# A change to a kernel

A Trainium2 kernel in Tile. Each change is traced through the code before it is run; then its result is given, and at the end why.

## The inputs

From the reference program:

~~~python
D_MODEL = 1024
BATCH = 1
SEQ = 256
DEPTH = 4
N_MIXERS = 3
N_GDN = (DEPTH + 2) // 3
N_SB = (DEPTH + 1) // 3
N_DSA = DEPTH // 3
D_FF = 2816
NORM_EPS = 1e-6
ROPE_THETA = 500000.0
Q_BLOCK = 128
GDN_HEADS = 8
GDN_HEAD_DIM = 128
GDN_DIM = GDN_HEADS * GDN_HEAD_DIM
GDN_CONV = 4
GDN_CHUNK = 64
GDN_IN = 4 * GDN_DIM + 2 * GDN_HEADS
SB_HEADS = 8
SB_HEAD_DIM = 128
SB_DIM = SB_HEADS * SB_HEAD_DIM
DSA_HEADS = 8
DSA_Q_RANK = 384
DSA_KV_RANK = 256
DSA_ROPE_DIM = 32
DSA_NOPE_DIM = 96
DSA_QK_DIM = DSA_ROPE_DIM + DSA_NOPE_DIM
DSA_V_DIM = 128
DSA_IDX_HEADS = 8
DSA_IDX_DIM = 64
DSA_TOPK_MAX = 256
DSA_IN = DSA_Q_RANK + DSA_KV_RANK + DSA_ROPE_DIM + DSA_IDX_DIM + DSA_IDX_HEADS
DEPTH_2 = 2
GLA_HEADS = 4
GLA_DK = 128
GLA_DV = 128
GLA_QK = GLA_HEADS * GLA_DK
GLA_V = GLA_HEADS * GLA_DV
GLA_GATE_RANK = 16
GLA_GATE_NORM = 16.0
GLA_CHUNK = 64
GMLP_GROUPS = 4
GMLP_GROUP_CH = 128
GMLP_WIDTH = GMLP_GROUPS * GMLP_GROUP_CH
GMLP_CHUNK = 128
MOBA_HEADS = 4
MOBA_HD = 128
def setup_inputs(seed=0):
    out = dict(first_inputs(seed))
    for name, value in second_inputs(seed + 1).items():
        if name != "x":
            out[name + "_2"] = value
    return out
def setup_inputs(seed=0):
    import zlib
    import numpy as np
    out = dict(_drawn_inputs(seed))
    spreads = {}
    factors = {'dsa_cq_norm': 3.186,
     'dsa_ckv_norm': 8.0,
     'dsa_kidx_norm': 3.281,
     'b_gate_2': 7.629,
     'gla_norm_w_2': 26.928,
     'gmlp_ln_g_2': 52.31,
     'gmlp_ln_b_2': 50.008,
     'gmlp_b_s_2': 2.996}
    for name, (base, spread) in spreads.items():
        noise = np.random.default_rng([zlib.crc32(name.encode()), seed]).standard_normal(out[name].shape)
        drawn = base * np.exp(spread * noise) if base else spread * noise
        out[name] = jnp.asarray(drawn.astype(out[name].dtype))
    for name, factor in factors.items():
        out[name] = (out[name] * factor).astype(out[name].dtype)
    return out
~~~

## The kernel

This version passes the check below. Parts that the changes do not touch are left out, as marked.

~~~python
from collections import deque
from contextlib import ExitStack, contextmanager
import numpy as np
import concourse.bacc as bacc
import concourse.bass as bass
import concourse.tile as tile
from concourse import mybir
from concourse.bass_utils import run_bass_kernel_spmd
from concourse.masks import make_identity
F32 = mybir.dt.float32
F32R = mybir.dt.float32r
I32 = mybir.dt.int32
# ... lines 13 to 15 left out
P = 128
S = 256
D = 1024
NK = D // P
# ... lines 20 to 26 stand in the diff
ALPHA = 4**0.25
def pack(a):
    k, n = a.shape
    return a.reshape(k // P, P, n).transpose(1, 0, 2).reshape(P, -1)
def cols(v):
    return v.reshape(-1, P).T
class Params:
    def __init__(self):
        self.parts, self.at, self.n = [], {}, 0
    def add(self, name, a):
        assert a.shape[0] == P and a.ndim == 2
        self.parts.append(a)
        self.at[name] = (self.n, a.shape[1])
        self.n += a.shape[1]
# ... lines 41 to 50 left out
def rows(v):
    return np.broadcast_to(v.reshape(1, -1), (P, v.size))
def padded(w):
    return np.concatenate([w, np.zeros((w.shape[0], P - w.shape[1]), w.dtype)], axis=1)
def gdn_blocks(w, wo):
    z = lambda c: [pack(w[:512, c : c + 512]), pack(w[512:, c : c + 512])]
# ... lines 57 to 65 stand in the diff
        for t in (2, 0, 1):
            c = t * 1024 + g * 512
            out += [pack(w[:512, c : c + 512]), pack(w[512:, c : c + 512])]
# ... lines 69 to 89 left out
    f1, f2 = i["w_ff1_2"][l], i["w_ff2_2"][l]
# ... lines 91 to 117 left out
def layout(i, stages):
    blocks = []
# ... lines 120 to 128 stand in the diff
        if st[0] == "s":
            l = int(st[1])
            blocks += second_blocks(i, l)
# ... lines 132 to 134 left out
            small[f"{st}_gup"] = np.concatenate([i["w_gate_up_2"][l], i["b_gate_2"][l][None]], axis=0)
            for n in ("gmlp_ln_g", "gmlp_ln_b", "ln1_g", "ln1_b", "ln2_g", "ln2_b"):
                small[f"{st}_{n}"] = i[n + "_2"][l].reshape(1, -1)
# ... lines 138 to 146 stand in the diff
                prm.add(f"{st}_conv", i["gdn_conv"][j].reshape(4, 24, P).transpose(2, 1, 0).reshape(P, 96))
                prm.add(f"{st}_al", rows(i["gdn_a_log"][j]))
                prm.add(f"{st}_dt", rows(i["gdn_dt_bias"][j]))
# ... lines 150 to 152 left out
            else:
                n = ["w_in", "w_uq", "w_qidx", "w_uk", "w_uv", "w_out"]
                blocks += dsa_blocks(*[i["dsa_" + z][j] for z in n])
# ... lines 156 to 162 stand in the diff
        self.t = [b.t(2, S, dt=F32R) for _ in range(n // 2)] + [b.t(S, dt=F32R).unsqueeze(1) for _ in range(n % 2)]
    def __getitem__(self, i):
# ... lines 165 to 185 stand in the diff
    def rank(self, p):
        now, self.tc.cur_priority = self.tc.cur_priority, p
        yield
        self.tc.cur_priority = now
    def behind(self, a, b):
        if b is not None:
            nosync = mybir.DependencyInfo(mybir.DependencyClass.NoSync, mybir.DependencyReason.DATA)
            self.tc.add_manual_dep(a.ins, b.ins.name, nosync, reason="order")
    def uid(self, s):
        self.n += 1
        return f"{s}_{self.n}"
# ... lines 197 to 199 left out
    def sb(self, shape, tag, dt=F32, bufs=4):
        return self.ap.tile(shape, dt, tag=tag, name=self.uid(tag), bufs=bufs)
    def bank(self, tag):
        return self.ps.tile([P, 512], F32, tag=tag, name=self.uid(tag), bufs={"acc": 4}.get(tag, 2))
    def t(self, *shape, dt=F32):
        n = int(np.prod(shape))
        i = self.slots.popleft()
        t = self.ap.tile([P, 512], dt, tag=f"s{i}", name=self.uid(f"s{i}"), bufs=1)[:, :n]
        self.owner[t.tensor.name] = i
        if len(shape) == 1:
            return t
        names = "abc"[: len(shape)]
        return t.rearrange(f"p ({' '.join(names)}) -> p {' '.join(names)}", **dict(zip(names[1:], shape[1:])))
    def ts(self, k, *shape, dt=F32):
        return [self.t(*shape, dt=dt) for _ in range(k)]
    def free(self, *tiles):
        for t in tiles:
            if isinstance(t, (list, tuple)):
                self.free(*t)
            elif isinstance(t, Blocks):
                self.free(*t.t)
            else:
                self.slots.append(self.owner.pop(t.tensor.name))
    def weights(self, a, b):
        nc = self.nc
        w = self.widths[self.cur]
        assert w == a * b, (w, a, b, self.cur)
        self.cur += 1
        st = self.wp.tile([P, 2048], F32, tag="st", name=self.uid("st"), bufs=ST)
# ... lines 229 to 238 stand in the diff
        for i in range(0, a, n):
            m = min(n, a - i) * b
# ... lines 241 to 255 stand in the diff
        return rows
    def w2(self):
        return self.weights(4, 512) + self.weights(4, 512)
    def mm3(self, out, xh, xl, wh, wl, start, stop):
        mm = self.nc.tensor.matmul
        mm(out, xh, wh, start=start, stop=False)
        mm(out, xh, wl, start=False, stop=False)
        mm(out, xl, wh, start=False, stop=stop)
    def rsqrt(self, v, n):
        V = self.nc.vector
        i1 = self.sb([P, n], f"rsi{n}", I32)
        i2 = self.sb([P, n], f"rsj{n}", I32)
        y = self.sb([P, n], f"rsy{n}")
        a = self.sb([P, n], f"rsa{n}")
        V.tensor_scalar(i1, v.bitcast(I32), 1, -1, ALU.logical_shift_right, ALU.bitwise_xor)
        V.tensor_scalar(i2, i1, 0x5F3759E0, None, ALU.add)
        src = i2.bitcast(F32)
        for _ in range(3):
            V.scalar_tensor_tensor(a, src, -0.5, src, ALU.mult, ALU.mult)
            V.tensor_tensor(a, a, v, ALU.mult)
            V.scalar_tensor_tensor(y, a, 1.5, src, ALU.add, ALU.mult)
            src = y
        return y
    def rsqrt1(self, v):
        V = self.nc.vector
# ... lines 281 to 289 left out
        V.tensor_scalar(q, h, 0.375, -1.25, ALU.mult, ALU.add)
# ... lines 291 to 341 stand in the diff
        for t in range(2):
            dg = self.sb([P, P], "dg", bufs=2)
            self.nc.vector.tensor_scalar(dg, self.ident, r[t], None, ALU.mult)
            self.nc.tensor.matmul(ps[:, t * P : t * P + P], self.ones, dg, start=True, stop=True)
        rb = self.t(S)
        self.nc.scalar.copy(rb, ps)
        return rb
    def accumulate(self, acc, pairs, first, last):
        ws = [self.weights(2, 1024) for _ in pairs]
        n = len(pairs)
        order = [(i, a, t, c) for i in range(n) for a in range(2) for t in range(2) for c in range(2)]
        if last:
            self.mark = None
            order = [(i, a, t, c) for t in range(2) for c in range(2) for i in range(n) for a in range(2)]
        for i, a, t, c in order:
            if last and t and self.mark is None:
                self.mark = self.tc.cur_priority
            (hT, lT), (wh, wl) = pairs[i], ws[i][a]
            q = slice(t * P, t * P + P)
# ... lines 361 to 366 stand in the diff
        XH, XL = X
        w = self.w2()
        order = [(k, t) for t in range(2) for k in range(NK)] if first else [(k, t) for k in range(NK) for t in range(2)]
        for i, (k, t) in enumerate(order):
            if i == len(order) // 2:
                self.mid = self.tc.cur_priority
            if first and i == 3:
                self.finish()
            wh, wl = w[k]
            q = slice(t * P, t * P + P)
            self.mm3(banks[t], XH[:, k, q], XL[:, k, q], wh, wl, k == 0, k == NK - 1)
# ... lines 378 to 435 stand in the diff
        w = self.w2()
        banks = [self.bank(tag) for _ in range(2)]
        mm = self.nc.tensor.matmul
        for k, (wh, wl) in enumerate(w):
# ... lines 440 to 460 left out
    def feat2(self, X, w, hp):
        b = self.bank("mm")
        for a in range(2):
            self.proj_feat(*X, w, b[:, a * S : a * S + S], hp * 2 + a)
        return b
    def gdn(self, x, st):
        nc, par = self.nc, self.par
        V, A, G_ = nc.vector, nc.scalar, nc.gpsimd
        mm = nc.tensor.matmul
        tri, low = par("tri"), par("low")
        bc = lambda ap, n: ap.unsqueeze(1).to_broadcast([P, n, ap.shape[-1]])
        last = lambda ap: ap.unsqueeze(2).to_broadcast([P, ap.shape[1], P])
# ... lines 473 to 490 stand in the diff
        A.copy(baT[0:16, :], b[0:16, :S])
        b = self.bank("tr")
# ... lines 493 to 504 left out
        A.activation(e2, e2, AF.Exp, scale=-1.0)
        A.activation(sp, e2, AF.Ln, bias=1.0)
# ... lines 507 to 515 left out
        b = self.bank("tr")
        mm(b[:, 0:16], tri, g, start=True, stop=True)
# ... lines 518 to 524 stand in the diff
            e, gm = self.ts(2, 4, P)
            V.tensor_tensor(gm, bc(low, 4), last(g[:, c, G * 4 : G * 4 + 4]), ALU.mult)
            ps = self.bank("tr")
# ... lines 528 to 549 left out
        at = lambda z, h, c: z[h // 2][:, h % 2, c * P : c * P + P]
# ... lines 551 to 648 left out
        def scan(G):
# ... lines 650 to 698 left out
                mm(hb(ps, h), qk[G, 1][:, h, :], u1[:, h, :], start=True, stop=True)
# ... lines 700 to 706 stand in the diff
            self.free(sq)
            V.tensor_tensor(so, so, rq[:, t], ALU.mult)
            V.tensor_tensor(so, so, rq[:, t], ALU.mult)
            V.tensor_scalar(so, so, 1.0 / P, EPS, ALU.mult, ALU.add)
            V.tensor_tensor(sg, self.rsqrt(so, 4), rq[:, t], ALU.mult)
            z = zs[G][t]
            ps = self.bank("tr")
# ... lines 714 to 750 stand in the diff
        f = lambda z: z.rearrange("p a b -> p (a b)")
        if scale is None:
            nc.scalar.copy(f(hT), ps)
            nc.vector.tensor_tensor(f(lT), ps, f(hT).bitcast(F32), ALU.subtract)
        else:
            nc.scalar.activation(f(hT), ps, AF.Copy, scale=scale)
            nc.vector.scalar_tensor_tensor(f(lT), ps, scale, f(hT).bitcast(F32), ALU.mult, ALU.subtract)
        return hT, lT
    def transpose_pair(self, get):
        ps = self.bank("tr")
        for a in range(2):
            for t in range(2):
                self.nc.tensor.transpose(ps[:, a * S + t * P : a * S + t * P + P], get(a, t), self.ident)
        return ps
    def stick(self, x, st):
# ... lines 766 to 773 stand in the diff
            nc.gpsimd.affine_select(v, v, [[0, 2], [1, P]], ALU.is_gt, 0.0, base=0, channel_multiplier=-1)
# ... lines 775 to 784 stand in the diff
            for scale, dst in ((P**-0.5, q), (1.0, k)):
# ... lines 786 to 789 left out
            for hp in range(2):
                po = self.bank("tr")
                for a in range(2):
# ... lines 793 to 809 left out
                    mm(o[:, P:], v[1][:, h * P : h * P + P], at[:, S:384], start=False, stop=True, skip_group_check=True)
                    self.free(e, sp, at)
# ... lines 812 to 821 stand in the diff
        h = r // 2
# ... lines 823 to 834 left out
        V, A = self.nc.vector, self.nc.scalar
        mm = self.nc.tensor.matmul
        ps = self.bank(tag)[:, 0:384]
# ... lines 838 to 842 left out
        parts = list(enumerate((slice(0, P), slice(P, 384))))
# ... lines 844 to 854 left out
        mm = nc.tensor.matmul
        ps, pt = self.bank(tag)[:, 0:384], self.t(384)
# ... lines 857 to 862 left out
    def halvesT(self, get, n, g):
        nc = self.nc
        H, L = Blocks(self, n), Blocks(self, n)
# ... lines 866 to 873 left out
    def dsa(self, x, st):
        nc, par = self.nc, self.par
# ... lines 876 to 883 stand in the diff
        pr, pk = self.ts(2, 488), self.ts(2, 256)
        for t in range(2):
# ... lines 886 to 900 stand in the diff
        for t in range(2):
            for i, z in enumerate((pr[t][:, 0:384], pk[t], pr[t][:, 416:480])):
                n = z.shape[1]
                junk = self.t(n)
# ... lines 905 to 909 left out
        rq, rkv = ([rn[:, 3 * t + i : 3 * t + i + 1] for t in range(2)] for i in range(2))
# ... lines 911 to 920 left out
        ki = self.t(4, 64).rearrange("p (t a) b -> p t a b", t=2)
# ... lines 922 to 938 left out
        ps = self.bank("tr")[:, :S]
# ... lines 940 to 980 left out
        for G in range(2):
# ... lines 982 to 997 left out
        ps = self.bank("tr")[:, :S]
# ... lines 999 to 1003 left out
        for hp in range(4):
# ... lines 1005 to 1033 left out
        pairs = []
        for hp in range(4):
            po = self.bank("tr")
            p = ready[hp] if hp < 2 else soft(hp, "mm")
            for a in range(2):
                h = slice((hp % 2 * 2 + a) * P, (hp % 2 * 2 + a + 1) * P)
                self.weigh(po[:, a * S : a * S + S], p[a], [v[t][hp // 2][:, h] for t in range(2)], "mm")
# ... lines 1041 to 1050 stand in the diff
        q = self.nc.gpsimd if self.cur else self.nc.sync
        for c in range(0, src.shape[-1], 512):
# ... lines 1053 to 1068 stand in the diff
        self.cmask = self.cp.tile([P, 384], F32, name="cmask")
# ... lines 1070 to 1074 left out
        V = nc.vector
# ... lines 1076 to 1105 left out
    def next(self, t, z):
        self.holds += [[None] * 2 + ["gpsimd"] * 2, [z] * 4][t]
    def deepnorm(self, x, acc, gname, bname):
        nc = self.nc
        V = nc.vector
        g, b = self.row(gname), self.row(bname)
        done = None
# ... lines 1113 to 1162 stand in the diff
        for t in range(2):
# ... lines 1164 to 1170 left out
        E1, E2, E3 = (self.ts(2, 2, S) for _ in range(3))
        bend = self.sb([P, 2, 8], "bend")
        dec = self.sb([P, 4, 4], "dec")
        for hp in range(2):
# ... lines 1175 to 1186 left out
        A.activation(dec.rearrange("p h c -> p (h c)"), f2(bend), AF.Exp)
        self.free(la)
# ... lines 1189 to 1201 stand in the diff
        sg = tokproj(AF.Silu)
        at = self.ts(2, 4, P)
# ... lines 1204 to 1245 left out
        pa = [self.halves(self.transpose_pair(lambda a, t: sg[t][:, (2 * j + a) * P : (2 * j + a + 1) * P]), par(f"{st}_on")) for j in range(2)]
        self.free(sg)
        (lg,), (lb,) = self.row(f"{st}_gmlp_ln_g"), self.row(f"{st}_gmlp_ln_b")
        ws = self.t(4, P)
        nc.gpsimd.dma_start(f2(ws), self.d[f"{st}_ws"])
        nc.gpsimd.affine_select(ws, ws, [[0, 4], [1, P]], ALU.is_ge, 0.0, base=0, channel_multiplier=-1)
# ... lines 1252 to 1254 left out
        for dst in (qT, kT):
            w = self.w2()
            q = self.ts(2, 512)
            for t in range(2):
                b = self.bank("mm")
# ... lines 1260 to 1267 stand in the diff
            self.free(q)
# ... lines 1269 to 1271 left out
        for hp in range(2):
# ... lines 1273 to 1289 left out
        pb = []
        for j in range(2):
# ... lines 1292 to 1300 left out
            pb.append(self.halves(y))
            self.free(y)
# ... lines 1303 to 1308 stand in the diff
            w = [(h[:, a, :], l[:, a, :], *z) for (h, l), rows in zip(pairs, [self.weights(2, 1024) for _ in pairs]) for a, z in enumerate(rows)]
# ... lines 1310 to 1325 left out
        pairs = [self.halves(f2(z)) for z in sums]
        self.free(sums)
        acc = self.accs()
# ... lines 1329 to 1335 stand in the diff
            A.activation(rl, b, AF.Relu)
# ... lines 1337 to 1341 left out
        hh = [square(b) for b in b2]
        for ch in range(8):
            nxt = None
# ... lines 1345 to 1350 left out
            if ch == 0:
                with self.rank(self.mid):
                    prev = [self.halves(self.transpose_pair(lambda a, t: hh[t][:, (2 * j + a) * P : (2 * j + a + 1) * P])) for j in range(2)]
                self.free(hh)
            if ch == 7:
                self.free(*X)
# ... lines 1357 to 1376 stand in the diff
                x = self.ffn(x, st)
            elif st in ("m0", "m3"):
                x = self.gdn(x, st)
            elif st == "m1":
# ... lines 1381 to 1409 stand in the diff
    r = run_bass_kernel_spmd(nc, [arrays], core_ids=[0])
    return r.results[0]["out"].reshape(1, S, D)
~~~

## The check

Each version is built for the chip and then run in the instruction-level simulator with its race detector on. The run must end, and the outputs must be finite and agree with the reference within bounds. A version can fail by a data race, a semaphore race, a deadlock, NaN or inf, wrong values, a read of memory that it has not written, or a refusal by the build. The simulator fills memory that was never written with NaN and refuses most reads of bytes that still belong to an earlier tile. Tile gives a tile its slot at its first write; tiles of one tag take their slots in the order in which the code first writes them, while other ready work may be reordered; a deadlock over slots is found when the kernel is built.

## Change 1, to the kernel above

~~~diff
--- before.py
+++ after.py
@@ -20,7 +20,7 @@
 DFF = 2816
 NCH = DFF // 256
 EPS = 1e-6
-SLOTS = 53
+SLOTS = 57
 ST = 3
 WB = 6
 LN_EPS = 1e-5
@@ -57,9 +57,7 @@
     out = z(3072) + [pack(padded(w[:, 4096:]))]
     for c in (1024, 1536, 2048, 0, 2560, 512, 3584):
         out += z(c)
-    for g in range(2):
-        out += [pack(wo[g * 512 : g * 512 + 512, c * 512 : c * 512 + 512]) for c in range(2)]
-    return out
+    return out + [pack(wo[k * 256 : k * 256 + 256]) for k in range(4)]
 def sb_blocks(w, wo):
     out = []
     for g in range(2):
@@ -120,9 +118,9 @@
     inv = np.float32(1.0) / np.float32(500000.0) ** (np.arange(16, dtype=np.float32) * np.float32(2.0 / 32))
     small = {"inv": inv.astype(np.float32).reshape(1, 16)}
     small |= {"pos": np.ascontiguousarray(i["positions_2"].reshape(2, P).T)}
+    prm, gains = Params(), Params()
     if "final" in stages:
-        small["final_g"] = i["final_norm"].reshape(1, D)
-    prm = Params()
+        gains.add("final", cols(i["final_norm"]))
     constants(prm)
     for st in stages:
         l = int(st[1]) if st[0] in "acm" else 0
@@ -138,9 +136,9 @@
         elif st[0] in "ac":
             n = "ffn1" if st[0] == "a" else "ffn2"
             blocks += ffn_blocks(i[n + "_w_gu"][l], i[n + "_w_down"][l])
-            small[f"{st}_g"] = i[n + "_norm"][l].reshape(1, D)
+            gains.add(st, cols(i[n + "_norm"][l]))
         elif st[0] == "m":
-            small[f"{st}_g"] = i["mix_norm"][l].reshape(1, D)
+            gains.add(st, cols(i["mix_norm"][l]))
             j = l // 3
             if l % 3 == 0:
                 blocks += gdn_blocks(i["gdn_w_in"][j], i["gdn_w_out"][j])
@@ -156,7 +154,7 @@
                 prm.add(f"{st}_cq", cols(i["dsa_cq_norm"][j]))
                 prm.add(f"{st}_ckv", cols(i["dsa_ckv_norm"][j]))
                 prm.add(f"{st}_ki", rows(i["dsa_kidx_norm"][j]))
-    return blocks, prm, small
+    return blocks, prm, gains, small
 class Blocks:
     def __init__(self, b, n):
         self.n = n
@@ -165,21 +163,24 @@
         p, k, s = i
         return self.t[k // 2][p, k % 2, s]
 class Build:
-    def __init__(self, nc, tc, ctx, dram, shapes, prm):
+    def __init__(self, nc, tc, ctx, dram, shapes, prm, gains):
         self.nc, self.tc, self.d = nc, tc, dram
         self.widths, self.cur, self.off = shapes, 0, 0
-        self.prm_at = prm.at
+        self.prm_at, self.gains_at = prm.at, gains.at
         pool = lambda name, **k: ctx.enter_context(tc.tile_pool(name=name, bufs=1, **k))
         self.cp = pool("const")
         self.wp = pool("wst")
         self.ap = pool("act")
         self.ps = pool("ps", space=PSUM)
-        self.n, self.mark, self.split, self.holds, self.aholds = 0, None, None, deque(), deque()
+        self.n, self.mark, self.holds = 0, None, deque()
         self.slots, self.owner = deque(range(SLOTS)), {}
         self.ident = self.cp.tile([P, P], F32, name="ident")
         make_identity(nc, self.ident)
         self.prm = self.cp.tile([P, prm.n], F32, name="prm")
-        self.later = [(6, lambda: nc.sync.dma_start(self.prm, dram["prm"]))]
+        self.gains = self.cp.tile([P, max(gains.n, 1)], F32, name="gains")
+        self.ones = self.cp.tile([P, P], F32, name="ones")
+        nc.vector.memset(self.ones, 1.0)
+        self.loads = deque()
     def exp_ln(self):
         self.tc.keep_in_program_order(self.nc.scalar.preload_act_table_set("natural_log_exp_and_others"))
     @contextmanager
@@ -229,10 +230,9 @@
         src = self.d["w"][self.off : self.off + P * w].rearrange("(p w) -> p w", p=P)
         n = 2 if self.cur <= 2 else 1
         for z in range(0, w, w // n):
-            last = nc.sync.dma_start(st[:, z : z + w // n], src[:, z : z + w // n])
-        for k, load in self.later:
-            if k == self.cur:
-                self.behind(load(), last)
+            nc.sync.dma_start(st[:, z : z + w // n], src[:, z : z + w // n])
+            if self.loads:
+                self.loads.popleft()()
         self.off += P * w
         rows = []
         n = 1024 // b
@@ -241,15 +241,11 @@
             q = slice(i * b, i * b + m)
             h = self.wp.tile([P, 1024], F32R, tag="wh", name=self.uid("wh"), bufs=WB)
             l = self.wp.tile([P, 1024], F32R, tag="wl", name=self.uid("wl"), bufs=WB)
-            hold = self.aholds.popleft() if self.aholds else None
             for o in range(0, m, 512):
-                z = nc.scalar.copy(h[:, o : min(m, o + 512)], st[:, i * b + o : i * b + min(m, o + 512)])
-                self.behind(z, hold)
+                nc.scalar.copy(h[:, o : min(m, o + 512)], st[:, i * b + o : i * b + min(m, o + 512)])
             hold = self.holds.popleft() if self.holds else None
             e = nc.gpsimd if hold == "gpsimd" else nc.vector
             z = e.tensor_tensor(l[:, :m], st[:, q], h[:, :m].bitcast(F32), ALU.subtract)
-            if self.cur == 1:
-                self.split = z
             if hold and hold != "gpsimd":
                 self.behind(z, hold)
             rows += [(h[:, z : z + b], l[:, z : z + b]) for z in range(0, m, b)]
@@ -291,51 +287,49 @@
         V.tensor_scalar(q, q, h, 1.875, ALU.mult, ALU.add)
         V.tensor_scalar(z, y, q, None, ALU.mult)
         return z
-    def rms_r(self, x, t):
+    def split(self, x, g):
+        H, L = Blocks(self, NK), Blocks(self, NK)
+        o = self.gains_at[g][0]
+        for k in range(NK):
+            z, h, gk = x[k // 2][:, k % 2, :], H[:, k, :], self.gains[:, o + k : o + k + 1]
+            self.nc.scalar.activation(h, z, AF.Copy, scale=gk)
+            self.nc.vector.scalar_tensor_tensor(L[:, k, :], z, gk, h.bitcast(F32), ALU.mult, ALU.subtract)
+        return H, L
+    def norm(self, x):
         nc = self.nc
-        ss = self.sb([P, 2], "ss")
-        for c in range(2):
-            junk = self.t(512)
-            nc.scalar.activation(junk, x[:, t, c * 512 : c * 512 + 512], AF.Square, accum_out=ss[:, c : c + 1])
-            self.free(junk)
-        v = self.sb([P, 1], "msq")
-        z = nc.vector.tensor_scalar(v, ss[:, 0:1], ss[:, 1:2], 1.0 / D, ALU.add, ALU.mult)
-        self.behind(z, self.split)
-        nc.vector.tensor_scalar(v, v, EPS, None, ALU.add)
-        return self.rsqrt1(v)
-    def xT(self, x, g):
+        with self.rank(self.mid):
+            sq = self.ts(4, 2, S)
+            for j in range(4):
+                nc.scalar.activation(sq[j], x[j], AF.Square)
+                if j in (1, 2):
+                    nc.gpsimd.tensor_tensor(sq[j], sq[j], sq[j - 1], ALU.add)
+            ps = self.bank("tr")
+            for t in range(2):
+                for i in range(4):
+                    nc.tensor.matmul(ps[:, t : t + 1], sq[2 + i // 2][:, i % 2, t * P : t * P + P], self.ones[:, 0:1], start=t == 0 and i == 0, stop=i == 3, skip_group_check=True)
+            self.free(sq)
+            v = self.sb([P, 2], "msq")
+            nc.vector.tensor_scalar(v, ps[:, 0:2], 1.0 / D, EPS, ALU.mult, ALU.add)
+            y = self.rsqrt(v, 2)
+            r = [y[:, t : t + 1] for t in range(2)]
+            return r, self.along(r)
+    def xT(self, x):
         nc = self.nc
         H, L = Blocks(self, NK), Blocks(self, NK)
-        g = g and self.row(g)
         def part(t):
             for c in range(2):
-                src = x[:, t, c * 512 : c * 512 + 512]
-                if g:
-                    xg = self.t(512)
-                    nc.vector.tensor_tensor(xg, src, g[c], ALU.mult)
-                    src = xg
                 ps = self.bank("tr")
                 for j in range(4):
-                    nc.tensor.transpose(ps[:, j * P : j * P + P], src[:, j * P : j * P + P], self.ident)
+                    nc.tensor.transpose(ps[:, j * P : j * P + P], x[t][c][:, j * P : j * P + P], self.ident)
                 at = lambda z, j: z.t[c * 2 + j][:, :, t * P : t * P + P]
                 p = ps.rearrange("p (a b) -> p a b", a=4)
                 for j in range(2):
-                    za = nc.scalar.copy(at(H, j), p[:, 2 * j : 2 * j + 2, :])
+                    nc.scalar.copy(at(H, j), p[:, 2 * j : 2 * j + 2, :])
                 for j in range(2):
-                    zv = nc.vector.tensor_tensor(at(L, j), p[:, 2 * j : 2 * j + 2, :], at(H, j).bitcast(F32), ALU.subtract)
-                if g:
-                    self.free(xg)
-            return za, zv
-        def finish():
-            part(1)
-            if g:
-                self.free(g)
+                    nc.vector.tensor_tensor(at(L, j), p[:, 2 * j : 2 * j + 2, :], at(H, j).bitcast(F32), ALU.subtract)
+        self.finish = lambda: part(1)
         with self.rank(self.mark or self.tc.cur_priority):
-            za, zv = part(0)
-        if not self.cur:
-            self.aholds += [None] * 1 + [za] * 5
-            self.holds += [None] * 1 + [zv] * 5
-        self.finish = finish
+            part(0)
         return H, L
     def along(self, r):
         ps = self.bank("tr")[:, :S]
@@ -361,6 +355,23 @@
             s = slice(c * 512, c * 512 + 512)
             self.mm3(acc[t][c], hT[:, a, q], lT[:, a, q], wh[:, s], wl[:, s], first and i == 0 and a == 0, last and i == n - 1 and a == 1)
         self.free(*pairs)
+    def accumulateT(self, acc, pairs, first, last):
+        ws = [self.weights(2, 1024) for _ in pairs]
+        mm = self.nc.tensor.matmul
+        rows = [(i, a) for i in range(len(pairs)) for a in range(2)]
+        order = [(*r, j) for r in rows for j in range(4)]
+        if last:
+            order = [(*r, j) for j in range(4) for r in rows]
+        for i, a, j in order:
+            (h, l), (wh, wl) = (z[:, a, :] for z in pairs[i]), ws[i][a]
+            begin, end = first and (i, a) == rows[0], last and (i, a) == rows[-1]
+            for f in range(2):
+                out = acc[j][:, f * S : f * S + S]
+                s = slice((2 * j + f) * P, (2 * j + f + 1) * P)
+                mm(out, wh[:, s], h, start=begin and f == 0, stop=False, skip_group_check=True)
+                mm(out, wh[:, s], l, start=False, stop=False, skip_group_check=True)
+                mm(out, wl[:, s], h, start=False, stop=end, skip_group_check=True)
+        self.free(*pairs)
     def accs(self):
         return [[self.bank("acc") for c in range(2)] for t in range(2)]
     def cols512(self, X, banks, first=False):
@@ -378,58 +389,41 @@
     def ffn(self, x, st):
         nc = self.nc
         V, A = nc.vector, nc.scalar
-        X = self.xT(x, f"{st}_g")
-        acc = self.accs()
+        X = self.split(x, st)
+        acc = [self.bank("acc") for _ in range(4)]
         f = lambda z: z.rearrange("p a b -> p (a b)")
-        gu = [self.bank("mm") for _ in range(2)]
-        r = [None, None]
-        self.cols512(X, gu, True)
-        r[0] = self.rms_r(x, 0)
-        r[1] = self.rms_r(x, 1)
-        hh = self.t(2, S)
-        for t in range(2):
-            sg = self.t(256)
-            A.activation(sg, gu[t][:, :256], AF.Silu, scale=r[t])
-            V.tensor_tensor(hh[:, t, :], gu[t][:, 256:], sg, ALU.mult)
-            self.free(sg)
-        r2, rb = self.sb([P, 2], "r2"), []
-        for t in range(2):
-            V.tensor_scalar(r2[:, t : t + 1], r[t], 0.5, None, ALU.mult)
-        def up():
-            banks = self.feat4(X)
-            if not rb:
-                with self.rank(self.mid):
-                    rb.append(self.along(r))
+        f3 = lambda z: z.rearrange("p (a s) -> p a s", a=2)
+        prev = rb = None
+        for ch in range(NCH):
+            g, u = (f3(b) for b in self.feat4(X))
+            if ch == 0:
+                _, rb = self.norm(x)
+                rbs = rb.unsqueeze(1).to_broadcast([P, 2, S])
             sg, h = self.ts(2, 2, S)
-            g, u = (b.rearrange("p (a s) -> p a s", a=2) for b in banks)
-            V.tensor_tensor(sg, g, rb[0].unsqueeze(1).to_broadcast([P, 2, S]), ALU.mult)
+            V.tensor_tensor(sg, g, rbs, ALU.mult)
             A.activation(sg, sg, AF.Silu)
             V.tensor_tensor(h, u, sg, ALU.mult)
-            pair = self.halves(f(h))
+            nxt = self.halves(f(h))
             self.free(sg, h)
-            return pair
-        for ch in range(NCH):
-            nxt = up() if ch < NCH - 1 else None
-            if ch == 0:
-                with self.rank(self.mid):
-                    prev = self.halves(self.transpose_pair(lambda a, t: hh[:, t, a * P : a * P + P]))
-                    self.free(hh)
-            if ch < NCH - 2:
-                self.accumulate(acc, [prev], ch == 0, False)
-            elif nxt:
-                self.free(*X, rb)
-                self.accumulate(acc, [prev, nxt], False, True)
+            if ch == NCH - 1:
+                self.free(*X)
+                self.accumulateT(acc, [prev, nxt], False, True)
+            elif prev:
+                self.accumulateT(acc, [prev], ch == 1, False)
             prev = nxt
-        for t in range(2):
-            for c in range(2):
-                s = slice(c * 512, c * 512 + 512)
-                V.scalar_tensor_tensor(x[:, t, s], acc[t][c], r2[:, t : t + 1], x[:, t, s], ALU.mult, ALU.add)
+        for j in range(4):
+            y = self.t(2, S)
+            V.scalar_tensor_tensor(y, f3(acc[j]), 0.5, rbs, ALU.mult, ALU.mult)
+            V.tensor_tensor(x[j], x[j], y, ALU.add)
+            self.free(y)
+        self.free(rb)
         return x
-    def residual(self, x, acc):
-        for t in range(2):
-            for c in range(2):
-                s = slice(c * 512, c * 512 + 512)
-                self.nc.vector.tensor_tensor(x[:, t, s], acc[t][c], x[:, t, s], ALU.add)
+    def residual(self, x, pairs):
+        acc = [self.bank("acc") for _ in range(4)]
+        for j in range(2):
+            self.accumulateT(acc, pairs[2 * j : 2 * j + 2], j == 0, j == 1)
+        for j in range(4):
+            self.nc.vector.tensor_tensor(x[j], acc[j].rearrange("p (a s) -> p a s", a=2), x[j], ALU.add)
         return x
     def feat4(self, X, tag="mm"):
         XH, XL = X
@@ -473,18 +467,19 @@
         hv = lambda z: z.rearrange("p (h n) -> p h n", h=4)
         hb = lambda z, h: z[:, h * P : h * P + P]
         units = [(G, c) for G in range(2) for c in range(2)]
-        X = self.xT(x, f"{st}_g")
-        r = [self.rms_r(x, 0), None]
-        def zproj(first=False):
+        X = self.split(x, st)
+        def zproj():
             banks = [self.bank("mm") for _ in range(2)]
+            self.cols512(X, banks)
+            return banks
+        def silu(banks):
             zs = self.ts(2, 512)
-            self.cols512(X, banks, first)
-            if first:
-                r[1] = self.rms_r(x, 1)
             for t in range(2):
                 A.activation(zs[t], banks[t], AF.Silu, scale=r[t])
             return zs
-        zs = [zproj(True), None]
+        banks = zproj()
+        r, rb = self.norm(x)
+        zs = [silu(banks), None]
         b = self.bank("mm")
         self.proj_feat(*X, self.weights(8, P), b[:, :S], 0)
         baT = self.t(S)
@@ -518,7 +513,6 @@
         mm(b[:, 16:32], low, g, start=True, stop=True)
         eg = self.sb([P, 2, 2, 8], "eg")
         A.activation(eg.rearrange("p k t n -> p (k t n)"), b[:, :32], AF.Exp)
-        rb = self.along(r)
         cw = par(f"{st}_conv")
         E = {}
         for G, c in units:
@@ -700,7 +694,7 @@
             V.tensor_tensor(o1, hv(ps), tmp, ALU.add)
             self.free(u0, u1, state, qk[G, 0], qk[G, 1], tmp, q)
             return (o0, o1), rq
-        def gate(G, t, o, rq):
+        def gate(G, t, o, rq, pairs):
             so, sg, sq = self.sb([P, 4], "so"), self.sb([P, 4], "sg"), self.t(4, P)
             A.activation(sq, o[t], AF.Square)
             V.tensor_reduce(so, sq, mybir.AxisListType.X, ALU.add)
@@ -714,37 +708,26 @@
             for h in range(4):
                 V.scalar_tensor_tensor(hb(z, h), o[t][:, h, :], sg[:, h : h + 1], hb(z, h), ALU.mult, ALU.mult)
                 nc.tensor.transpose(hb(ps, h), hb(z, h), self.ident)
-            hT, lT = self.t(4, P, dt=F32R), self.t(4, P, dt=F32R)
             on = par(f"{st}_on")
-            w = lambda z: z.rearrange("p a b -> p (a b)")
-            A.activation(w(hT), ps, AF.Copy, scale=on)
-            V.scalar_tensor_tensor(w(lT), ps, on, w(hT).bitcast(F32), ALU.mult, ALU.subtract)
+            for j, (hT, lT) in enumerate(pairs):
+                p, h, l = hv(ps)[:, 2 * j : 2 * j + 2, :], *(z[:, :, t * P : t * P + P] for z in (hT, lT))
+                A.activation(h, p, AF.Copy, scale=on)
+                V.scalar_tensor_tensor(l, p, on, h.bitcast(F32), ALU.mult, ALU.subtract)
             self.free(z, o[t])
-            return hT, lT
-        def out(pairs):
-            ws = [self.weights(4, 512) for _ in range(2)]
-            for t, (hT, lT) in enumerate(pairs):
-                if t:
-                    self.mark = self.tc.cur_priority
-                for c, w in enumerate(ws):
-                    b = self.bank("mm")
-                    for h in range(4):
-                        self.mm3(b, hT[:, h, :], lT[:, h, :], *w[h], h == 0, h == 3)
-                    s = slice(c * 512, c * 512 + 512)
-                    V.tensor_tensor(x[:, t, s], b, x[:, t, s], ALU.add)
-                self.free(hT, lT)
+        def gates(G, o, rq):
+            pairs = [self.ts(2, 2, S, dt=F32R) for _ in range(2)]
+            for t in range(2):
+                gate(G, t, o, rq, pairs)
+            return pairs
         for G in range(2):
             solve(G)
         a = scan(0)
-        pa = [gate(0, t, *a) for t in range(2)]
+        pairs = gates(0, *a)
         b = scan(1)
         self.free(rb)
-        zs[1] = zproj()
+        zs[1] = silu(zproj())
         self.free(*X)
-        pb = [gate(1, t, *b) for t in range(2)]
-        out(pa)
-        out(pb)
-        return x
+        return self.residual(x, pairs + gates(1, *b))
     def halves(self, ps, scale=None):
         nc = self.nc
         hT, lT = self.ts(2, 2, S, dt=F32R)
@@ -766,8 +749,7 @@
         nc, par = self.nc, self.par
         V, A = nc.vector, nc.scalar
         mm = nc.tensor.matmul
-        X = self.xT(x, f"{st}_g")
-        r = [self.rms_r(x, 0), None]
+        X = self.split(x, st)
         pairs = []
         def strict(z):
             v = z[:, 0:384].rearrange("p (a b) -> p a b", a=3)[:, 0:3:2, :]
@@ -775,10 +757,9 @@
         for G in range(2):
             banks = [self.bank("mm") for _ in range(2)]
             q, k, v = self.ts(2, 2, S), self.ts(2, 2, S), self.ts(2, 512)
-            self.cols512(X, banks, G == 0)
+            self.cols512(X, banks)
             if G == 0:
-                r[1] = self.rms_r(x, 1)
-                rb = self.along(r)
+                r, rb = self.norm(x)
                 self.exp_ln()
             for t in range(2):
                 A.activation(v[t], banks[t], AF.Copy, scale=r[t])
@@ -812,10 +793,7 @@
                 pairs.append(self.halves(po))
             self.free(q, k, v)
         self.free(X, rb)
-        acc = self.accs()
-        for j in range(2):
-            self.accumulate(acc, pairs[2 * j : 2 * j + 2], j == 0, j == 1)
-        return self.residual(x, acc)
+        return self.residual(x, pairs)
     def rope(self, out, z, o, i, r, cos, sin):
         V = self.nc.vector
         g = z.shape[1]
@@ -876,8 +854,7 @@
         V, A = nc.vector, nc.scalar
         mm = nc.tensor.matmul
         f2 = lambda z: z.rearrange("p a b -> p (a b)")
-        X = self.xT(x, f"{st}_g")
-        r = self.rms_r(x, 0)
+        X = self.split(x, st)
         cs = lambda n, t: par(n).rearrange("p (t h) -> p t h", t=2)[:, t, :]
         w1 = self.weights(4, 488) + self.weights(4, 488)
         w2 = self.weights(8, 256)
@@ -886,15 +863,15 @@
             b = self.bank("mm")
             self.proj_tok(*X, w1, b[:, :488], t)
             if t == 0:
-                self.finish()
-            A.activation(pr[t], b[:, :488], AF.Copy, scale=r)
+                self.mid = self.tc.cur_priority
+                r, rb = self.norm(x)
+                self.free(rb)
+            A.activation(pr[t], b[:, :488], AF.Copy, scale=r[t])
             if t:
                 CH, CL = self.halvesT(lambda t, j: pr[t][:, j * P : j * P + P], 3, par(f"{st}_cq"))
             b = self.bank("mm")
             self.proj_tok(*X, w2, b[:, :256], t)
-            A.activation(pk[t], b[:, :256], AF.Copy, scale=r)
-            if t == 0:
-                r = self.rms_r(x, 1)
+            A.activation(pk[t], b[:, :256], AF.Copy, scale=r[t])
         self.free(*X)
         KH, KL = self.halvesT(lambda t, j: pk[t][:, j * P : j * P + P], 2, par(f"{st}_ckv"))
         ms = self.sb([P, 2, 3], "dms")
@@ -1041,10 +1018,7 @@
             pairs.append(self.halves(po))
             self.free(qT[hp], kT[hp])
         self.free(v, mask)
-        acc = self.accs()
-        for j in range(2):
-            self.accumulate(acc, pairs[2 * j : 2 * j + 2], j == 0, j == 1)
-        return self.residual(x, acc)
+        return self.residual(x, pairs)
     def row(self, name):
         src = self.d[name]
         out = []
@@ -1053,16 +1027,21 @@
             out.append(self.t(512))
             q.dma_start(out[-1], src[:, c : c + 512].to_broadcast([P, 512]))
         return out
-    def final(self, x):
-        g = self.row("final_g")
-        for t in range(2):
-            r = self.rms_r(x, t)
+    def final(self, x, rb):
+        nc = self.nc
+        o = self.gains_at["final"][0]
+        for k in range(NK):
+            z = x[k // 2][:, k % 2, :]
+            nc.vector.scalar_tensor_tensor(z, z, self.gains[:, o + k : o + k + 1], rb, ALU.mult, ALU.mult)
+        out = [self.ts(2, 512) for _ in range(2)]
+        for t in range(2):
             for c in range(2):
-                s = slice(c * 512, c * 512 + 512)
-                done = self.nc.vector.scalar_tensor_tensor(x[:, t, s], x[:, t, s], r, g[c], ALU.mult, ALU.mult)
-            self.next(t, done)
-        self.free(g)
-        return x
+                ps = self.bank("tr")
+                for j in range(4):
+                    nc.tensor.transpose(ps[:, j * P : j * P + P], x[c * 2 + j // 2][:, j % 2, t * P : t * P + P], self.ident)
+                nc.scalar.copy(out[t][c], ps)
+        self.free(x)
+        return out
     def turns(self):
         nc = self.nc
         self.cosp, self.sinp = self.angles()
@@ -1113,50 +1092,66 @@
         for t in range(2):
             st = self.sb([P, 2, 6], "lnst")
             for c in range(2):
-                s = slice(c * 512, c * 512 + 512)
-                z = V.scalar_tensor_tensor(x[:, t, s], x[:, t, s], ALPHA, acc[t][c], ALU.mult, ALU.add)
+                z = V.scalar_tensor_tensor(x[t][c], x[t][c], ALPHA, acc[t][c], ALU.mult, ALU.add)
                 self.behind(z, None if gname == self.end else done)
-                V.bn_stats(st[:, c, :], x[:, t, s])
+                V.bn_stats(st[:, c, :], x[t][c])
             mv = self.sb([P, 2], "lnmv")
             V.bn_aggr(mv, st)
             V.tensor_scalar(mv[:, 1:2], mv[:, 1:2], LN_EPS, None, ALU.add)
             rs = self.rsqrt1(mv[:, 1:2])
             for c in range(2):
-                z = x[:, t, c * 512 : c * 512 + 512]
+                z = x[t][c]
                 V.scalar_tensor_tensor(z, z, mv[:, 0:1], g[c], ALU.subtract, ALU.mult)
                 done = V.scalar_tensor_tensor(z, z, rs, b[c], ALU.mult, ALU.add)
             self.next(t, done)
         self.free(g, b)
         return x
-    def second(self, x, st):
+    def second(self, x, st, start):
         nc, par = self.nc, self.par
         V, A = nc.vector, nc.scalar
         mm = nc.tensor.matmul
         f2 = lambda z: z.rearrange("p a b -> p (a b)")
-        X = self.xT(x, None)
+        X = self.split(x, "final") if start else self.xT(x)
+        r, rb = (1.0, 1.0), None
         def tokproj(func, dst=None):
             w = self.w2()
             dst = dst or self.ts(2, 512)
             for t in range(2):
                 b = self.bank("mm")
                 self.proj_tok(*X, w, b, t)
-                A.activation(dst[t], b, func)
+                A.activation(dst[t], b, func, scale=r[t])
             return dst
+        def scaled(z, b):
+            if rb is None:
+                return b
+            V.tensor_tensor(f2(z), b, rb.unsqueeze(1).to_broadcast([P, 2, S]), ALU.mult)
+            return f2(z)
         def featproj(func, tag="mm"):
             dst = self.ts(2, 2, S)
             for z, b in zip(dst, self.feat4(X, tag)):
-                A.activation(f2(z), b, func)
+                A.activation(f2(z), scaled(z, b), func)
             return dst
         v = self.ts(2, 512)
         banks = [self.bank("mm") for _ in range(2)]
-        self.cols512(X, banks, True)
-        for t in range(2):
-            A.copy(v[t], banks[t])
+        self.cols512(X, banks, not start)
+        cos, sin = self.cosp, self.sinp
+        if start:
+            r, rb = self.norm(x)
+            x = self.final(x, rb)
+            cos, sin = (self.sb([P, 2, 16], n, bufs=1) for n in ("cosr", "sinr"))
+            for t in range(2):
+                V.tensor_scalar(cos[:, t], self.cosp[:, t], r[t], None, ALU.mult)
+                V.tensor_scalar(sin[:, t], self.sinp[:, t], r[t], None, ALU.mult)
+        for t in range(2):
+            A.activation(v[t], banks[t], AF.Copy, scale=r[t])
         b = self.bank("mm")
         self.proj_feat(*X, self.weights(8, P), b[:, :S], 0)
         lrT, gup = self.t(S), self.t(512)
         V.memset(lrT[0:17, :], 1.0)
-        A.copy(lrT[0:16, :], b[0:16, :S])
+        if start:
+            V.tensor_tensor(lrT[0:16, :], b[0:16, :S], rb[0:16], ALU.mult)
+        else:
+            A.copy(lrT[0:16, :], b[0:16, :S])
         nc.gpsimd.dma_start(gup[0:17, :], self.d[f"{st}_gup"])
         la, e = self.ts(2, 512), self.ts(2, 512)
         self.exp_ln()
@@ -1189,13 +1184,13 @@
         qd, ki, kd = self.ts(2, 2, S), self.ts(2, 2, S), self.ts(2, 4, P)
         w = self.w2()
         for hp in range(2):
-            b = self.feat2(X, w, hp)
+            b = scaled(qd[hp], self.feat2(X, w, hp))
             V.scalar_tensor_tensor(f2(qd[hp]), b, P**-0.5, f2(E1[hp]), ALU.mult, ALU.mult)
         w = self.w2()
         for hp in range(2):
-            b = self.feat2(X, w, hp)
+            b = scaled(ki[hp], self.feat2(X, w, hp))
+            V.tensor_tensor(f2(E3[hp]), b, f2(E3[hp]), ALU.mult)
             V.tensor_tensor(f2(ki[hp]), b, f2(E2[hp]), ALU.mult)
-            V.tensor_tensor(f2(E3[hp]), b, f2(E3[hp]), ALU.mult)
             ps = self.transpose_pair(lambda a, t: E3[hp][:, a, t * P : t * P + P])
             A.copy(f2(kd[hp]), ps)
         self.free(E1, E2, E3)
@@ -1260,8 +1255,8 @@
                 self.proj_tok(*X, w, b, t)
                 z = b.rearrange("p (h n) -> p h n", h=4)
                 o = q[t].rearrange("p (h n) -> p h n", h=4)
-                A.copy(o[:, :, 32:], z[:, :, 32:])
-                self.rope(o, z, 0, 0, 32, self.cosp[:, t, :], self.sinp[:, t, :])
+                A.activation(o[:, :, 32:], z[:, :, 32:], AF.Copy, scale=r[t])
+                self.rope(o, z, 0, 0, 32, cos[:, t, :], sin[:, t, :])
             for j in range(2):
                 ps = self.transpose_pair(lambda a, t: q[t][:, (2 * j + a) * P : (2 * j + a + 1) * P])
                 A.copy(f2(dst[j]), ps)
@@ -1303,6 +1298,8 @@
         self.free(v, lg, lb, ws, bs, u)
         gates = [featproj(AF.Sigmoid, "acc") + featproj(AF.Sigmoid) for _ in range(3)]
         self.free(*X)
+        if start:
+            self.free(rb)
         sums = gates[0]
         tags = ["acc"] * 4 + ["mm"] * 2
         for gt, pairs in zip(gates, (pa, pb, pc)):
@@ -1329,7 +1326,7 @@
         for j in range(2):
             self.accumulate(acc, pairs[2 * j : 2 * j + 2], j == 0, j == 1)
         x = self.deepnorm(x, acc, f"{st}_ln1_g", f"{st}_ln1_b")
-        X = self.xT(x, None)
+        X = self.xT(x)
         acc = self.accs()
         def square(b):
             rl, o = self.ts(2, 512)
@@ -1357,20 +1354,24 @@
             self.accumulate(acc, prev, ch == 0, ch == 7)
             prev = nxt
         return self.deepnorm(x, acc, f"{st}_ln2_g", f"{st}_ln2_b")
+    def load(self, stages):
+        nc = self.nc
+        nc.scalar.dma_start(self.gains, self.d["gains"])
+        x = self.ts(4, 2, S)
+        load = lambda z, src: lambda: nc.sync.dma_start(z, src)
+        self.loads += [load(x[j].rearrange("p a s -> p (a s)"), self.d["x"][:, j * 512 : j * 512 + 512]) for j in range(4)]
+        self.loads.popleft()()
+        self.loads += [lambda: None] * 4
+        self.loads.append(load(self.prm, self.d["prm"]))
+        return x
+    def store(self, x, stages):
+        for t in range(2):
+            for c, q in enumerate((self.nc.sync, self.nc.scalar)):
+                q.dma_start(self.d["out"][t * P : t * P + P, c * 512 : c * 512 + 512], x[t][c])
     def run(self, stages):
-        nc = self.nc
-        self.ones = self.cp.tile([P, P], F32, name="ones")
-        nc.vector.memset(self.ones, 1.0)
-        x = self.sb([P, 2, D], "x", bufs=1)
-        load = lambda t: nc.sync.dma_start(x[:, t, :], self.d["x"][t * P : t * P + P, :])
-        load(0)
-        self.later.append((2, lambda: load(1)))
-        if stages[0][0] not in "ac":
-            for _, z in self.later:
-                z()
-            self.later = []
+        x = self.load(stages)
         self.end = f"{stages[-1]}_ln2_g"
-        for st in stages:
+        for i, st in enumerate(stages):
             if "s0" in stages and st == ("c3" if "c3" in stages else stages[0]):
                 self.turns()
             if st[0] in "ac":
@@ -1381,29 +1382,25 @@
                 x = self.stick(x, st)
             elif st == "m2":
                 x = self.dsa(x, st)
-            elif st == "final":
-                x = self.final(x)
-            else:
-                x = self.second(x, st)
+            elif st != "final":
+                x = self.second(x, st, stages[i - 1] == "final")
         assert self.cur == len(self.widths)
-        for t in range(2):
-            for c, q in enumerate((nc.sync, nc.scalar)):
-                s = slice(c * 512, c * 512 + 512)
-                q.dma_start(self.d["out"][t * P : t * P + P, s], x[:, t, s])
+        self.store(x, stages)
 def build(inputs, stages=STAGES):
     inp = {k: np.asarray(v) for k, v in inputs.items()}
-    blocks, prm, small = layout(inp, stages)
+    blocks, prm, gains, small = layout(inp, stages)
     arrays = {
-        "x": np.ascontiguousarray(inp["x"].reshape(S, D)),
+        "x": pack(inp["x"].reshape(S, D).T),
         "w": np.concatenate([b.reshape(-1) for b in blocks]),
         **small,
         "prm": np.ascontiguousarray(np.concatenate(prm.parts, axis=1)),
+        "gains": np.ascontiguousarray(np.concatenate(gains.parts, axis=1)),
     }
     nc = bacc.Bacc("TRN2", target_bir_lowering=False, num_devices=1)
     d = {k: nc.dram_tensor(k, a.shape, mybir.dt.from_np(a.dtype), kind="ExternalInput").ap() for k, a in arrays.items()}
     d["out"] = nc.dram_tensor("out", (S, D), F32, kind="ExternalOutput").ap()
     with tile.TileContext(nc) as tc, ExitStack() as ctx:
-        Build(nc, tc, ctx, d, [b.shape[1] for b in blocks], prm).run(stages)
+        Build(nc, tc, ctx, d, [b.shape[1] for b in blocks], prm, gains).run(stages)
     return nc, arrays
 def kernel(**inputs):
     nc, arrays = build(inputs)
~~~

### Trace

1. Hunks in order.
- `SLOTS` 53 to 57; each slot is 2048 B.
- `gdn_blocks`: output weights become four row blocks of 256.
- `layout`: norm gains move to `gains` columns.
- `Build.__init__`: new const tiles `gains` and `ones`; `later` becomes the deque `loads`.
- `weights`: each `st` DMA piece pops one entry of `loads`; `aholds` and `split` ordering are dropped.
- `rms_r` is replaced by `split` and `norm` (tag "tr", new tags `rs?2`). `xT` takes token-major tiles `x[t][c]`.
- `accumulateT` is added, using the four "acc" banks.
- `ffn`, `gdn`, `stick`, `dsa`, `residual`: x becomes four feature-major slot tiles.
- `final`: scales, then transposes back through "tr".
- `deepnorm`, `second`: indexing `x[t][c]`, and `scaled`, `cosr`, `sinr`, `start`.
- `load`, `store`, `run`, `build`: packed x, `gains` input.

2. Space. Before: 53 × 2048 + 8192 for the "x" tile = 116736 B. After: 57 × 2048 = 116736 B. `gains` holds 13 vectors × 8 columns × 4 B = 416 B, `cosr` and `sinr` 128 B each, and the `rs?2` tags a few hundred bytes. Growth is small and the full total is not printed.

3. GDN output weights. `pack(wo[k * 256 : k * 256 + 256])` gives [128, 2048], which meets `w == a * b` for `weights(2, 1024)`. Row half a of block k is head 2k + a. `gates` fills pair j with `hv(ps)[:, 2 * j : 2 * j + 2, :]`, heads 2j and 2j + 1 of the group, so pairs 0 to 3 match blocks 0 to 3. The 3584 block is consumed by `silu(zproj())` before `residual`, in layout order.

4. `ffn` weight order, NCH = 11. Old: gu0, gu1, d0, ..., gu10, d9, d10. New: trip 0 takes gu0; trip 1 takes gu1 and d0 with `first` true; trip 5 takes gu5 and d4; trip 10 takes gu10, d9 and d10. The orders are identical.

5. Does `accumulateT` lose sums in a shared bank? Bank j holds f = 0 at columns 0 to 255 and f = 1 at 256 to 511. `start=begin and f == 0` is issued first and clears the bank's bits. The f = 1 matmul then finds clear bits and overwrites, as the Trainium skill's "PSUM — Partial Sum Buffer" states for one clearing matmul with disjoint columns. Later rows add. This closes.

6. `norm` sums. sq1 = x1² + x0², sq2 = x2² + sq1, sq3 = x3²; the matmuls read `sq[2 + i // 2]`, so sq2 and sq3, both halves. The total over 1024 features is right. The GpSimd adds touch SBUF only. `start` is set only at t = 0, i = 0, and column 1 overwrites on clear bits.

7. Who writes x before its first read? `load` allocates `x = self.ts(4, 2, S)` in the first four slots. It puts four lambdas in `loads` and runs exactly one with `self.loads.popleft()()`: the DMA into x[0]. Four no-ops and the `prm` load are appended. Remaining: x1, x2, x3, four no-ops, prm.

8. Who pops the rest? Only `weights`, after each `st` DMA piece. At its first call `self.cur` is 1 and n = 2, so x1 and x2 are loaded; at the second, x3 and a no-op. Blocks 3, 4 and 5 pop the remaining no-ops, and block 6 issues `prm`, before the mixer needs it.

9. Is there a `weights` call before x[1] is read? `run` calls `self.load(stages)`, sets `self.end`, and enters the loop. With an ffn stage first, `turns` is not due until c3. `ffn` opens with `X = self.split(x, st)`. Inside `split`, k = 0 and 1 read x[0], which has its DMA. At k = 2, `z = x[k // 2][:, k % 2, :]` is x[1], and `nc.scalar.activation(h, z, AF.Copy, scale=gk)` reads it. At k = 4 and 6 the reads are of x[2] and x[3]. The first `weights` call comes only afterwards, through `self.feat4(X)` and its `w = self.w2()`.

10. Could deferral rescue this? The old `xT` held back token half 1 in `finish`, run by `cols512` at i == 3 after `w2()` had issued the late load. The new `split` has no deferred part. Dependencies follow traced program order: the activation at k = 2 is traced with no earlier write, and the later DMA into x[1] becomes a write after that read. Priority cannot turn it into a producer. Other possible first stages, `gdn`, `stick` and `dsa`, also call `split` before any `weights`, and the old branch that flushed pending loads for non-ffn starts is gone. The finding is certain on every schedule: six of the eight `split` columns read x tiles with no write before them.

11. `gains`: `nc.scalar.dma_start(self.gains, self.d["gains"])` precedes `split`. `ones` is set by memset in `__init__`. Both are in order.

12. `self.mid` in `ffn`: `norm` uses it after `feat4`, and `__init__` does not set it. The rest of `feat4` is left out, so whether it assigns `mid` stays open. It would come after the `split` reads in any case.

13. `scaled` passes `f2(z)` and `b` as [128, 512] with rb as [128, 2, 256]. The element counts agree; the Trainium skill does not say whether the builder demands equal shapes. This is a later refusal risk at most.

14. `final`: block 4c + j comes from `x[c * 2 + j // 2][:, j % 2]`, and the output layout is right. In `second`, E3 is now written before ki is overwritten, so the in-place `b` keeps its value.

15. Ranking. The read of x[1], x[2] and x[3] before their DMAs is met first, in the opening `split` of the first stage, and depends on no timing. The forecast is a failure as a read of memory not yet written. The build may catch it as a tile without a slot, and NaN would follow if such reads were let through.

Verdict before the run: it reads memory that it has not written, or goes out of bounds (chance of passing: 5 in 100).

### Result

The version read memory that it had not written, or went out of bounds.

~~~text
RuntimeError: Attempt to read data for sbuf tensor s1_2_78 (id: 11) accessed memory that's uninitialized
~~~

## Trying a fix

Steps 7 to 10 found this fault. In the message, `s1_2_78` is on slot tag `s1`; the second uid given, after x[0] on `s0`, makes it x[1]. A repair can trace the DMAs into x[1], x[2] and x[3] before the first `split`; `load` precedes every stage.

~~~diff
--- before.py
+++ after.py
@@ -1361,5 +1361,6 @@
         load = lambda z, src: lambda: nc.sync.dma_start(z, src)
         self.loads += [load(x[j].rearrange("p a s -> p (a s)"), self.d["x"][:, j * 512 : j * 512 + 512]) for j in range(4)]
-        self.loads.popleft()()
+        while self.loads:
+            self.loads.popleft()()
         self.loads += [lambda: None] * 4
         self.loads.append(load(self.prm, self.d["prm"]))
~~~

All four x tiles are written before `split` reads them, so each activation waits for its DMA. Four no-ops and `prm` remain: blocks 1 and 2 pop two no-ops each and block 3 issues `prm`, instead of block 6. Slots and bytes stay the same. The run got past the build, which makes a missing `mid` or a shape refusal unlikely; wrong values further on are the remaining risk, since the first fault could have hidden them. Chance of passing: 88 in 100.

The patched version passed the check.

The pass confirms that nothing but the missing x writes stopped the change; the patched version was not run on a chip. The patch cures the fault: all four x DMAs are traced before `split`. It gives up the interleaving of the loads of x[1] to x[3] with the first weight pieces and moves `prm` from block 6 to block 3. Tracing the first weight DMAs inside `load` as well could keep the interleaving.

## Why change 1 failed

The deciding rule comes from the code and the message: a write must be traced before its reader. The base kernel's late `load(1)` was safe because `xT` read only token half 0 at once; `finish` read half 1 at i == 3 in `cols512`, after `w2()` had issued the load. The result on a chip would be wrong too (not run): `split` would take old bytes for six of eight column blocks, and no fault would be raised.

The trace in hindsight. Steps 7 to 10 decided it, and their counts hold: one x DMA issued by `load`, x[1] and x[2] at the first `weights` call, x[3] at the second, `prm` at block 6, and six of eight `split` reads unwritten. The slot sum in step 2 recounts to 116736 B on both sides, and 13 gain vectors give 416 B.

Step 1 lists `ones` as a new const tile. That is false: the base kernel allocates and fills the same tile in `run`, and the change only moves it to `__init__`. This has no part in the failure.

Step 12 rested on left-out lines of `feat4`, and step 13 on unknown builder behaviour. The patched version left the use of `self.mid` in `norm` and the calls in `scaled` as they were and passed, so neither is a fault. Step 15's "The build may catch it" was a guess; the message reports a read of uninitialized data. The trace named no second fault, and the last run showed none.

To carry over. When DMA loads are queued to be issued by a later call, list for each tile the call that issues its DMA and check that it is traced before the first read. Do so again whenever the queue or a consumer changes, as here, where a consumer with a deferred half became one that reads everything at once.
